# Hybrid trunk layer of DeltaNet, gated linear attention and forgetting attention heads

A Trainium2 kernel in Tile, and a series of changes to it. Each change is traced through the code, then its result is given.

The kernel projects 16 meta rows and 512 tokens through weights that `load_half` streams in halves, each split into `hi` and `lo` F32R parts for TensorE. DeltaNet heads run in two groups of three (`dn_keys`, `dn_inverse`, `dn_values`, `dn_queries`, `dn_mix`), then come linear-attention pairs and softmax heads in `fox_head`, and last an output projection with a final norm. The `inproj` projections accumulate in the `psb` banks, while transposes and small products use `psm`; SBUF scratch comes from tagged slots such as `row` (seven buffers), `t15` and `six`. Tile derives the semaphores from tile accesses and gives each tag's slots out in code order. Added NoSync edges (`waits`, `sooner`, `later`, `paced`) pin chosen instructions to positions in the lists `splits`, `heads_` and `order`.

## The inputs

The reference program's inputs, by name, type and shape:

~~~text
x: float32 [1, 512, 2048]
meta_tokens: float32 [16, 2048]
norm_w: float32 [1, 2048]
w_in: float32 [1, 2048, 7585]
conv_w: float32 [1, 4, 2304]
a_log: float32 [1, 6]
dt_bias: float32 [1, 6]
dn_norm_w: float32 [1, 128]
w_gk2: float32 [1, 16, 320]
b_gk: float32 [1, 320]
gla_norm_w: float32 [1, 128]
b_f: float32 [1, 5]
w_out: float32 [1, 2048, 2048]
final_norm_w: float32 [2048]
~~~

## The kernel

This version passes the check below. Parts that the changes do not touch are left out, as marked.

~~~python
from contextlib import ExitStack
import concourse.bass as bass
import concourse.tile as tile
from concourse import mybir
from concourse._compat import with_exitstack
from concourse.masks import make_identity
F32 = mybir.dt.float32
F32R = mybir.dt.float32r
I32 = mybir.dt.int32
U8 = mybir.dt.uint8
BF16 = mybir.dt.bfloat16
AF = mybir.ActivationFunctionType
ALU = mybir.AluOpType
PSUM = bass.MemoryType.PSUM
DRAM = bass.MemoryType.DRAM
P = 128
D = 2048
KT = D // P
NM = 16
S = 512
T = NM + S
HT = T // 2
NB = S // P
EPS = 1e-6
H = 3
NN = NB * H
BIG = 1e30
LOW = -87.0
DN_HEADS, GLA_HEADS, FOX_HEADS = 6, 5, 5
SH = 10
NF = 4
NK = 8
H1 = 1
SKIP = 1
# ... lines 35 to 38 left out
    def run(start, n):
        return list(range(start, start + n))
# ... lines 41 to 43 left out
    def add(key, cols):
        name[key] = len(blocks)
        blocks.append(cols)
# ... lines 47 to 66 left out
GATE_COLS, COLS, BLOCK_OF = _cols()
NBLK = len(COLS) // P
@with_exitstack
def tile_hybrid_trunk(ctx, tc, xT, x_first, w_first, xtok, mtok, w_gate, w_in, w_out, w_dn, consts, lmask, fin_w, out, dbg=None):
# ... lines 71 to 73 left out
    pool = lambda n, b, **kw: ctx.enter_context(tc.tile_pool(name=n, bufs=b, **kw))
# ... lines 75 to 82 left out
    def row(name, dt=F32):
        return wk.tile([P, 3 + T], dt, tag="row", bufs=7, name=name)
    def t15(name, shape=(P, H, P), dt=F32):
        return wk.tile(list(shape), dt, tag="t15", bufs=6, name=name)
    V, A, G, PE = nc.vector, nc.scalar, nc.gpsimd, nc.tensor
    A.preload_act_table_set("natural_log_exp_and_others")
    def dump(name, ap):
        if name in dbg:
            nc.sync.dma_start(out=dbg[name], in_=ap)
    ident = cst.tile([P, P], F32, name="ident")
# ... lines 93 to 95 left out
    eps_c = cst.tile([P, 1], F32, name="eps_c")
    G.memset(eps_c, EPS)
    zero_c = cst.tile([P, 1], F32, name="zero_c")
    G.memset(zero_c, 0.0)
    cpk = cst.tile([P, 101], F32, name="cpk")
# ... lines 101 to 103 left out
    gsc = cst.tile([P, T], BF16, name="gsc")
# ... lines 105 to 107 left out
    lmk = cst.tile([P, 6, 64], U8, name="lmk")
    dnws = cst.tile([P, 1], F32, name="dnws")
    def more_constants():
        lm32 = wk.tile([P, 6, 64], I32, tag="t15", bufs=6, name="lm32")
        nc.sync.dma_start(out=cpk[:, 16:], in_=consts[:, 16:101])
        nc.sync.dma_start(out=lm32, in_=lmask)
        V.tensor_copy(lmk, lm32)
        V.tensor_scalar_mul(dnws, dnw, float(P) ** -0.5)
    raws = []
    def load_half(src, name, raw=None):
        if raw is None:
            raw = wp.tile([P, 1024], F32, tag="raw", name=f"raw{name}")
        ring.append(nc.sync.dma_start(out=raw, in_=src).ins)
        if moves:
            x = nc.sync.dma_start(**moves.pop(0)).ins
            tc.add_manual_dep(x, ring[-1].name, mybir.DependencyInfo(
                mybir.DependencyClass.NoSync, mybir.DependencyReason.DATA), reason="ring")
            ring.append(x)
        hi = wp.tile([P, 1024], F32R, tag="hi", name=f"whi{name}")
        lo = wp.tile([P, 1024], F32R, tag="lo", name=f"wlo{name}")
# ... lines 128 to 137 left out
    def split(raw, hi, lo):
        with tc.high_priority(offset=1000000):
            pace[0] = A.copy(hi, raw).ins
            pace[1] = V.tensor_tensor(out=lo, in0=raw, in1=hi.bitcast(F32), op=ALU.subtract).ins
            splits.append(pace[1])
            heads_.append(pace[0])
    pace, splits, heads_, waits = [None, None], [], [], []
    def paced(*ins):
        for x in ins:
            tc.add_manual_dep(x.ins, pace[x.ins.engine == pace[1].engine].name, mybir.DependencyInfo(
                mybir.DependencyClass.NoSync, mybir.DependencyReason.DATA), reason="paced")
    def raw_rows(src, name):
        raw = row(f"raw{name}")[:, : src.shape[-1]]
        nc.sync.dma_start(out=raw, in_=src)
        return raw, name
    def split_rows(raw, name):
        n = raw.shape[-1]
        both = six.tile([P, 2, 512], F32R, tag="six", name=f"w{name}")
        hi, lo = both[:, 0, :n], both[:, 1, :n]
        split(raw, hi, lo)
        return hi, lo
    def part(name, n=512):
        return hp.tile([P, T], F32R, tag="x", name=name)[:, :n]
    order, later, sooner = [], [], []
    PLACE = {
        "pss00": (('gv', 3), 72),
        "pss01": (('gk', 2), 2),
        "pss02": (('gk', 2), 26),
        "pss03": (('gk', 2), 46),
        "pg00": (('gk', 2), 76),
        "pss10": (('fv', 0), 8),
        "pss11": (('fv', 0), 46),
# ... lines 170 to 175 left out
    }
    def behind(mm, n):
        later.append((mm.ins, len(order) + n))
    head = {}
    def place(tile, mm):
        if tile in PLACE:
            key, n = PLACE.pop(tile)
            later.append((mm.ins, (key, n)))
    xh, xl = [], []
    rstd = cst.tile([P, T], F32, name="rstd")
# ... lines 186 to 194 left out
    def inproj_begin(key, meta=True, first=0):
        b = BLOCK_OF[key]
        n = (T - first) // 2
        parts = [(first, n), (first + n, n)] if meta else [(NM, S)]
        ps = [psb.tile([P, 512], F32, tag="b", name=f"pp{b}_{i}") for i in range(len(parts))]
        return b, ps, parts
    done = {}
    def inproj(key, meta=True, first=0):
        if key not in done:
            b, ps, parts = inproj_begin(key, meta, first)
            head[key] = len(order)
            for half in range(2):
                inproj_part(ps, parts, 8 * half, 8, *load_half(w_in[b, half], f"{b}_{half}"))
            done[key] = [(p_[:, :n], t0, n) for p_, (t0, n) in zip(ps, parts)]
        return done.pop(key)
    xs, raws_first = {}, {}
    def fetch_w(k):
        raws_first[k] = raw_rows(w_first[k], f"f{k}")
    def fetch_x(c):
        if c == 0:
            t = six.tile([P, 2, T + KT], F32, tag="six", name="xs0")
# ... lines 216 to 221 left out
        xs[c] = six.tile([P, 2, T], F32, tag="six", name=f"xs{c}")
# ... lines 223 to 225 left out
    def load_x(k):
# ... lines 227 to 232 left out
        if k == 0:
            raw, name = raws_first[0]
            both = six.tile([P, 2, 512], F32R, tag="six", name=f"w{name}")
# ... lines 236 to 245 left out
    pw = psm.tile([P, 512], F32, tag="m", name="warm")
# ... lines 247 to 263 left out
    ssq = wk.tile([P, 5, 2], F32, tag="ssq", bufs=1, name="ssq")
    rsc = wk.tile([P, 5], F32, tag="rsc", bufs=1, name="rsc")
    G.memset(ssq, 1.0)
    for b in range(5):
        r = NM if b == 4 else P
        for c in range(2):
            t = wp.tile([P, 1024], F32, tag=("raw", "hi", "lo")[(2 * b + c) % 3], name=f"xt{b}{c}")
# ... lines 271 to 276 left out
    pr = [psm.tile([P, 512], F32, tag="m", name=f"pr{a}") for a in range(2)]
# ... lines 278 to 282 left out
    wgr = wp.tile([P, 1024], F32, tag="raw", name="rawgate")
    nc.sync.dma_start(out=wgr, in_=w_gate)
    wg = []
    for i, tag in enumerate(("hi", "lo")):
        w3 = wp.tile([P, 8, P], F32R, tag=tag, name=f"wg{i}")
# ... lines 288 to 291 left out
    def evac(parts, dst, off=0, rows=slice(0, P), scale=None):
        for p_, t0, n in parts:
            o = dst[rows, off + t0 : off + t0 + n]
            if scale is None:
                V.tensor_tensor(out=o, in0=p_[rows], in1=rstd[rows, t0 : t0 + n], op=ALU.mult)
            else:
                V.scalar_tensor_tensor(out=o, in0=p_[rows], scalar=scale, in1=rstd[rows, t0 : t0 + n],
                                       op0=ALU.mult, op1=ALU.mult)
    maxes = []
    def silu(dst, src, name):
        n = src.shape[-1]
        t = row(f"st{name}")[:, :T]
        t = t[:, :n]
        maxes.append(G.tensor_scalar_max(t, src, LOW).ins)
        A.activation(t, t, AF.Exp, scale=-1.0)
        A.activation(t, t, AF.Ln, bias=1.0)
        A.activation(t, t, AF.Exp, scale=-1.0)
        V.tensor_tensor(out=dst, in0=src, in1=t, op=ALU.mult)
    zs, triples = {}, {}
    def z_slot(kind, h):
        if (kind, h // 3) not in triples:
            triples[kind, h // 3] = six.tile([P, 3, T], F32, tag="six", name=f"zs{kind}{h // 3}")
        return triples[kind, h // 3][:, h % 3, :S]
# ... lines 315 to 334 left out
    pgate = [psm.tile([P, 512], F32, tag="m", name=f"pgate{a}") for a in range(2)]
# ... lines 336 to 346 left out
    gcn = six.tile([P, T + 384], F32R, tag="six", name="gcn")
# ... lines 348 to 358 left out
    gw = six.tile([P, 3, T], F32, tag="six", name="gw")
    scm, gt, ga = gw[:, 0], gw[:, 1], gw[:, 2]
    gd = drp.tile([17, T], F32, name="gd")
    gcol = cst.tile([P, 5, 17], F32, name="gcol")
    def gates():
        esc = cst.tile([P, 1], F32, name="esc")
# ... lines 365 to 376 left out
        pt = psm.tile([P, 512], F32, tag="m", name="ptg")
        for b in range(NB):
            PE.transpose(pt[:, b * P : (b + 1) * P], ga[:, NM + b * P : NM + (b + 1) * P], ident)
        ptm = psm.tile([P, 512], F32, tag="m", name="ptgm")
# ... lines 381 to 385 left out
    KC = NK * P
    PAIRS = [(h, *b) for h in range(H1, FOX_HEADS) for b in (("fk", "fq"), ("fv", "fz"))][SKIP:]
    ti = drp.tile([len(PAIRS), 4, P, KC], F32, name="ti")
    tw = drp.tile([SH // 2, 4, P, 1024], F32, name="tw")
    zd = drp.tile([DN_HEADS + GLA_HEADS + FOX_HEADS - 1, P, S], F32, name="zd")
    def steps_of(jobs):
        for out_, in_ in jobs:
            if ("pair", 0) in head:
                for s in (slice(0, 64), slice(64, P)):
                    x = G.dma_start(out=out_[s], in_=in_[s], accum_op=ALU.add, max_dma_last_dim=2048)
                    tc.add_manual_dep(x.ins, pace[1].name, mybir.DependencyInfo(
# ... lines 397 to 401 left out
    def in_jobs(n):
        h, one, two = PAIRS[n]
        w = lambda key, half: w_in[BLOCK_OF[key, h], half][:, :KC]
        o = [ti[n, i] for i in range(4)]
        return [[(o[0], w(two, 0)), (o[2], w(one, 0)), (o[1], w(one, 0)), (o[3], w(one, 1))],
                [(o[0], w(two, 1)), (o[2], w(two, 0))], [(o[1], o[0])], [(o[3], o[1])]]
    def out_jobs(j):
        w = lambda i, J: w_dn[J, 2 * j + i]
        o = [tw[j, i] for i in range(4)]
        return [[(o[0], w(0, 1)), (o[2], w(1, 1)), (o[1], w(1, 1)), (o[3], w(1, 0))],
                [(o[0], w(0, 0)), (o[2], w(0, 1))], [(o[1], o[0])], [(o[3], o[1])]]
    def jobs(*groups):
        for g_ in groups:
            moves.extend(dict(out=o, in_=i) for o, i in g_[0])
        for st in range(1, 4):
            for g_ in groups:
                chores.append(steps_of(g_[st]))
    xt_ = {}
    XLATE = {2: 1, 4: 2, 5: 3}
    def x_sums(ks):
        three = {}
        for k in ks:
            three[k] = six.tile([P, 3, T], F32R, tag="six", name=f"t_{k}")
            V.memset(three[k][:, 0, 0:1].bitcast(F32), 0.0)
        for k in ks:
# ... lines 427 to 433 left out
            if k in XLATE:
                waits.append((x.ins, len(heads_) + XLATE[k], heads_))
            for i, (n, x, w, less) in enumerate((("t1", x12, w1, x11), ("t2", x22, w2, x12), ("t4", x21, w2, x22))):
                hi, lo = xt_[n, k] = o3[:, i, :HT], o3[:, i, HT:]
                y = V.scalar_tensor_tensor(out=x, in0=x, scalar=w, in1=less, op0=ALU.mult, op1=ALU.subtract)
                if k in XLATE and i == 0:
                    waits.append((y.ins, len(splits) + XLATE[k], splits))
                A.activation(hi, x, AF.Copy, scale=-1.0)
                V.scalar_tensor_tensor(out=lo, in0=x, scalar=-1.0, in1=hi.bitcast(F32), op0=ALU.mult,
                                       op1=ALU.subtract)
    def x_last():
        for k in range(NK):
# ... lines 446 to 451 left out
            tc.add_manual_dep(x.ins, kqs[-1].name, mybir.DependencyInfo(
# ... lines 453 to 456 left out
    def inproj_pair(n, c1, c2, each=None):
        h, one, two = PAIRS[n]
        b1, b2 = BLOCK_OF[one, h], BLOCK_OF[two, h]
        bank = lambda i: psb.tile([P, 512], F32, tag="b", name=f"pp{b1}_{i}")
        lo_, hi_, dead = slice(0, HT), slice(HT, T), slice(NM, HT)
        def product(p_, src, xx, first=False, cols=slice(0, HT)):
            third[0] += 1
            hi, lo = load_half(src, f"{b1}_{len(order)}", raws[0] if third[0] % 3 == 0 and 0 < n and h < FOX_HEADS - 1 else None)
# ... lines 465 to 516 left out
    def quarters():
        for j in pairs:
            a, b = (zs[heads[2 * j + i]] for i in range(2))
            raw[j] = dict(a11=a[:, t0], a12=b[:, t0], a21=a[:, t1], a22=b[:, t1], s1=zr[j][:, 2, :256], s3=a[:, t1])
    def first_sums():
        for r in raw.values():
            paced(V.tensor_tensor(out=r["s1"], in0=r["a22"], in1=r["a21"], op=ALU.subtract),
                  V.tensor_tensor(out=r["s3"], in0=r["a11"], in1=r["a21"], op=ALU.subtract))
    def bsl(b):
        return slice(NM + b * P, NM + (b + 1) * P)
    inverse = {}
    def dn_keys(g):
        st = {}
        hs = range(H * g, H * g + H)
        kT = six.tile([P, H, T], F32, tag="six", name=f"kT{g}")
        def decays():
            gb = six.tile([P, H, T], F32, tag="six", name=f"gb{g}")
            nc.scalar.dma_start(out=gb, in_=gd[6 + H * g : 6 + H * g + H, :].partition_broadcast(P))
            return gb
# ... lines 536 to 539 left out
        kd = six.tile([P, NN, P], F32, tag="six", name=f"kd{g}")
        at = six.tile([P, NN, P], F32, tag="six", name=f"at{g}")
        an = six.tile([P, NN, P], F32, tag="six", name=f"an{g}")
        sk = wk.tile([P, 5, H], F32, tag="sk", name=f"sk{g}")
        kdm = t15(f"kdm{g}")
        G.memset(kdm, 0.0)
        anm = wk.tile([NM, H, NM], F32, tag="anm", bufs=1, name=f"anm{g}")
        atm = wk.tile([NM, H, NM], F32, tag="atm", bufs=1, name=f"atm{g}")
        cols = wk.tile([P, 4 * 5 * H + 1], F32, tag="cols", name=f"cols{g}")
# ... lines 549 to 551 left out
        for b in (4, 0, 1, 2, 3):
            r = NM if b == 4 else P
            ts = slice(0, NM) if b == 4 else bsl(b)
            pk = psm.tile([P, 512], F32, tag="m", name=f"pk{g}{b}")
            for j in range(H):
                PE.transpose(pk[:r, j * P : (j + 1) * P], kT[:, j, ts], ident)
            for j in range(H):
                sq = wk.tile([P, P], BF16, tag="sq", name=f"sqk{g}{b}{j}")
                A.activation(sq[:r], pk[:r, j * P : (j + 1) * P], AF.Square, accum_out=sk[:r, b, j : j + 1])
            e = at[:, b * H : b * H + H, :] if b < 4 else atm
            with tc.issue_after(inverse[g - 1]) if g else ExitStack():
                for j in range(H):
                    x = V.tensor_scalar(e[:r, j, :], gb[:r, j, ts], gcl(b, j), 0.0, ALU.subtract, ALU.min)
                    if g == 0:
                        tc.add_manual_dep(x.ins, splits[-1].name, mybir.DependencyInfo(
# ... lines 567 to 587 left out
        for b in (4, 0, 1, 2, 3):
            r = NM if b == 4 else P
            ts = slice(0, NM) if b == 4 else bsl(b)
            pg = psm.tile([P, 512], F32, tag="m", name=f"pg{g}{b}")
# ... lines 592 to 598 left out
            for j in range(H):
                dst = an[:, b * H + j, :] if b < 4 else anm[:, j, :]
                V.scalar_tensor_tensor(out=dst, in0=pg[:r, j * r : (j + 1) * r], scalar=nb2[:r, b, j : j + 1],
                                       in1=e2[:r, j, :r], op0=ALU.mult, op1=ALU.mult)
        st.update(kT=kT, kd=kd, at=at, an=an, kdm=kdm, anm=anm, br=br, nbg=nbg, brm=cols[:, 20 * H :])
        return st
    def dn_inverse(g, st):
        an, anm = st["an"], st["anm"]
        ab_ = six.tile([NN * 4 + H, 1280], F32, tag="six", name=f"ab{g}")
        ab, ot = ab_[:, :1024], ab_[:, 1024:]
        G.memset(ab, 0.0)
        scr = drp.tile([NN * 4, 1024], F32, tag="scr", name=f"scr{g}", bufs=2)
# ... lines 611 to 614 left out
        scm_ = drp.tile([NM, H, NM], F32, tag="scm", name=f"scmeta{g}", bufs=2)
# ... lines 616 to 620 left out
        G.memset(ab[:, 0:1024:33], 1.0)
        a3 = ab.rearrange("p (a c) -> p a c", a=32)
        for j in range(1, 31):
            m = 31 - j
            t3 = ot[:, : m * j].rearrange("p (a c) -> p a c", a=m)
            x = V.tensor_tensor(out=t3, in0=a3[:, j + 1 :, j : j + 1].to_broadcast([NN * 4 + H, m, j]),
                                in1=a3[:, j : j + 1, 0:j].to_broadcast([NN * 4 + H, m, j]), op=ALU.mult)
            if g == 1 and j == 1:
                waits.append((x.ins, len(splits) + 2, splits))
            V.tensor_tensor(out=a3[:, j + 1 :, 0:j], in0=a3[:, j + 1 :, 0:j], in1=t3, op=ALU.add)
        sc2 = drp.tile([NN * 4, 1024], F32, tag="sc2", name=f"sc2{g}", bufs=2)
        sc3 = drp.tile([H, 1024], F32, tag="sc3", name=f"sc3{g}", bufs=2)
        nc.scalar.dma_start(out=sc2, in_=ab[: NN * 4])
        nc.scalar.dma_start(out=sc3, in_=ab[NN * 4 :])
        iv = six.tile([P, 4, NN, 32], F32, tag="six", name=f"iv{g}")
# ... lines 636 to 640 left out
        G.memset(um, 0.0)
        for o, x in (*((um[32 * j : 32 * j + 32, 32 * j : 32 * j + 32], xm[:, j]) for j in range(H)),
                     (uc.rearrange("p n c -> p (n c)"), xc.rearrange("p n c -> p (n c)"))):
            waits.append((V.transpose(o, x).ins, len(splits) + SP[g], splits))
        pm = psm.tile([P, NN, 32], F32, tag="m", name=f"pm{g}")
        for n in range(NN):
            for q in range(2):
                lo_, hi_ = slice(64 * q, 64 * q + 32), slice(64 * q + 32, 64 * q + 64)
                mm = PE.matmul(pm[lo_, n, :], an[hi_, n, lo_], uc[hi_, n, :], start=True, stop=True)
                if n + q == 0:
                    behind(mm, PM[g])
        for q in range(2):
            A.copy(m1[64 * q : 64 * q + 32], pm[64 * q : 64 * q + 32])
        pl = psm.tile([P, NN, 32], F32, tag="m", name=f"pl{g}")
        for n in range(NN):
            for q in range(2):
                lo_, hi_ = slice(64 * q, 64 * q + 32), slice(64 * q + 32, 64 * q + 64)
                mm = PE.matmul(pl[lo_, n, :], xc[lo_, n, :], m1[lo_, n, :], start=True, stop=True)
                if n + q == 0:
                    behind(mm, PM[g] + (26, 38)[g])
        for q in range(2):
            A.copy(l1[64 * q : 64 * q + 32], pl[64 * q : 64 * q + 32])
        uf = six.tile([P, NN, P], F32, tag="six", name=f"uf{g}")
        G.memset(uf, 0.0)
        for r in range(4):
            s = slice(32 * r, 32 * r + 32)
            x = A.copy(uf[s, :, s], uc[s])
            if g == 1:
                waits.append((x.ins, len(splits) + SP[g] + 1, heads_))
        for q in range(2):
            V.tensor_copy(uf[64 * q : 64 * q + 32, :, 64 * q + 32 : 64 * q + 64], l1[64 * q : 64 * q + 32])
        b64 = t15(f"b64{g}", (P, 6, 64))
        G.memset(b64, 0.0)
        for q in range(2):
            nsl = slice(q * 6, q * 6 + 6)
            for rr in (0, 32):
                x = V.tensor_copy(b64[64 * q + rr : 64 * q + rr + 32, :, rr : rr + 32], xc[rr : rr + 32, nsl])
                waits.append((x.ins, len(splits) + SP[g], splits))
            V.transpose(b64[64 * q + 32 : 64 * q + 64, :, 0:32], l1[:32, nsl])
        pn = psm.tile([P, 6, 64], F32, tag="m", name=f"pn{g}")
        for n in range(6):
            for q in range(2):
                mm = PE.matmul(pn[64 * q : 64 * q + 64, n, :], an[64:128, 6 * q + n, 0:64],
                               uf[64:128, 6 * q + n, 64:128], start=True, stop=True)
                if g + n + q == 0:
                    behind(mm, PM[g] + 80)
        m2 = t15(f"m2{g}", (P, 6, 64))
        A.copy(m2, pn)
        pu = [psm.tile([64, 6, 64], F32, tag="m", name=f"pu{g}{q}") for q in range(2)]
# ... lines 690 to 693 left out
        for q in range(2):
            inverse[g] = V.tensor_copy(uf[0:64, q * 6 : q * 6 + 6, 64:128], pu[q]).ins
        st.update(um=um, uf=uf)
    def dn_values(g, st):
        vp = six.tile([P, NN, P], F32, tag="six", name=f"vp{g}")
# ... lines 699 to 704 left out
        V.tensor_copy(fold[:, 1:], fold[:, 0].unsqueeze(1).to_broadcast([P, 3, 32]))
        st["fold"] = vpm3[:, 2]
        br = st["br"]
        brm = st["brm"]
        G.memset(brm, 0.0)
        for j in range(H):
            V.tensor_copy(brm[32 * j : 32 * j + NM], br[:NM, 4, j : j + 1])
        for j in range(H):
            h = H * g + j
            v = row(f"v{h}")[:, :T]
            conv_silu(("dv", h), 12 + h, v)
            pv = psm.tile([P, 512], F32, tag="m", name=f"pv{h}")
            for b in range(NB):
# ... lines 718 to 721 left out
        pv2 = psm.tile([P, 512], F32, tag="m", name=f"pvm{g}")
        PE.transpose(pv2[:, :P], vms, ident)
        V.tensor_scalar_mul(vpm, pv2[:, :P], brm)
        st.update(vp=vp, vpm=vpm)
    def dn_queries(g, st):
        qT = six.tile([P, H, T], F32, tag="six", name=f"qT{g}")
        for j in range(H):
            conv_silu(("dq", H * g + j), H * g + j, qT[:, j], meta=False)
        st["qT"] = qT
    def dn_mix(g, st):
        kT, kd, at, uf, qT, vp = (st[k] for k in ("kT", "kd", "at", "uf", "qT", "vp"))
        br, nbg = st["br"], st["nbg"]
        py = psm.tile([P, 512], F32, tag="m", name=f"pym{g}")
        PE.matmul(py[:, :P], st["um"], st["vpm"], start=True, stop=True)
        ym = t15(f"ym{g}", (P, P))
        A.copy(ym, py[:, :P])
        p0 = psm.tile([P, 512], F32, tag="m", name=f"ps0{g}")
        for j in range(H):
            PE.matmul(p0[:, j * P : (j + 1) * P], st["kdm"][:, j, :], ym, start=True, stop=True)
        sst = t15(f"s0{g}")
        A.copy(sst, p0[:, : H * P].rearrange("p (h d) -> p h d", h=H))
        sq_ = wk.tile([P, NB, H], F32, tag="sqq", name=f"sqq{g}")
        so_ = wk.tile([P, NB, H], F32, tag="soo", name=f"soo{g}")
        f_ = wk.tile([P, 2, NB, H], F32, tag="ff", name=f"ff{g}")
        egs, egls, ons = {}, {}, {}
        def query_sums():
            sums = wk.tile([P, H, 16], F32, tag="qsum", bufs=1, name=f"qsum{g}")
            for j in range(H):
                t = row(f"qs{H * g + j}")[:, :S]
                V.transpose(t, qT[:, j, NM:])
                G.tensor_tensor(out=t, in0=t, in1=t, op=ALU.mult)
                V.reduce_sum(sums[:, j], t.rearrange("p (m b) -> p m b", b=32), axis=mybir.AxisListType.X)
            pq = psm.tile([P, 512], F32, tag="m", name=f"pq{g}")
            PE.matmul(pq[:, : 16 * H], st["fold"], sums.rearrange("p h m -> p (h m)"),
                      start=True, stop=True)
            for i in range(4):
                r = slice(32 * i, 32 * i + 32)
                A.copy(sq_[r], pq[r, : 16 * H].rearrange("p (h b i) -> p b h i", h=H, i=4)[:, :, :, i])
            A.activation(f_[:, 0], sq_, AF.Ln, bias=eps_c)
            A.activation(f_[:, 1], f_[:, 0], AF.Exp, scale=-1.0)
        def gated(b):
            pt = psm.tile([P, 512], F32, tag="m", name=f"pt{g}{b}")
            for j in range(H):
                PE.transpose(pt[:, j * P : (j + 1) * P], ons[b][:, j, :], ident)
            for j in range(H):
                o = zs["dz", H * g + j][:, b * P : (b + 1) * P]
                V.scalar_tensor_tensor(out=o, in0=pt[:, j * P : (j + 1) * P], scalar=dnws[:, 0:1], in1=o,
                                       op0=ALU.mult, op1=ALU.mult)
        def soon(mm, b, i):
            if g == 1:
                sooner.append((mm.ins, MIX + 62 * b + (0, 22, 42)[i]))
        def late(mm, b, i):
            if g == 1:
                later.append((mm.ins, (("gv", 1), MIX + 62 * b + (0, 17, 36)[i])))
        def scores(b):
            ts = bsl(b)
            p1 = psm.tile([P, 512], F32, tag="m", name=f"pa{g}{b}")
            for j in range(H):
                PE.matmul(p1[:, j * P : (j + 1) * P], kT[:, j, ts], qT[:, j, ts], start=True, stop=True)
            atb = at[:, b * H : b * H + H, :]
            V.tensor_tensor(out=atb, in0=p1[:, : H * P].rearrange("p (h d) -> p h d", h=H), in1=atb, op=ALU.mult)
# ... lines 783 to 785 left out
            egl = wk.tile([P, H], F32, tag="egl", name=f"egl{g}{b}")
            V.tensor_copy(egl, eg[:, :, P - 1])
            G.tensor_tensor(out=eg, in0=eg, in1=qT[:, :, ts], op=ALU.mult)
            egs[b], egls[b] = eg, egl
        scores(0)
        for b in range(NB):
            ts, eg, egl = bsl(b), egs[b], egls[b]
            pk = psm.tile([P, 512], F32, tag="m", name=f"pks{g}{b}")
            for j in range(H):
                mm = PE.matmul(pk[:, j * P : (j + 1) * P], kT[:, j, ts], sst[:, j, :], start=True, stop=True)
            soon(mm, b, 0)
            z = t15(f"zz{g}{b}")
            for j in range(H):
                V.scalar_tensor_tensor(out=z[:, j, :], in0=pk[:, j * P : (j + 1) * P], scalar=nbg[:, b, j : j + 1],
                                       in1=vp[:, b * H + j, :], op0=ALU.mult, op1=ALU.add)
            py = psm.tile([P, 512], F32, tag="m", name=f"py{g}{b}")
            for j in range(H):
                mm = PE.matmul(py[:, j * P : (j + 1) * P], uf[:, b * H + j, :], z[:, j, :], start=True, stop=True)
                if j == 0:
                    late(mm, b, 1)
            soon(mm, b, 1)
            y = t15(f"y{g}{b}")
            A.copy(y, py[:, : H * P].rearrange("p (h d) -> p h d", h=H))
            if b == 0:
                query_sums()
            if b < NB - 1:
                pn = psm.tile([P, 512], F32, tag="m", name=f"psn{g}{b}")
# ... lines 813 to 824 left out
            po = psm.tile([P, 512], F32, tag="m", name=f"po{g}{b}")
            for j in range(H):
                pj = po[:, j * P : (j + 1) * P]
                PE.matmul(pj, at[:, b * H + j, :], y[:, j, :], start=True, stop=False)
                PE.matmul(pj, eg[:, j, :], sst[:, j, :], start=False, stop=True)
            for j in range(H):
                sq = wk.tile([P, P], BF16, tag="sq", name=f"sqo{g}{b}{j}")
# ... lines 832 to 844 left out
    def tok_values(parts, name, v, t512, t16):
        evac(parts, v)
        pv = psm.tile([P, 512], F32, tag="m", name=f"pv{name}")
# ... lines 848 to 850 left out
        pw = psm.tile([P, 512], F32, tag="m", name=f"pw{name}")
# ... lines 852 to 854 left out
    def gla_pair(p):
        R = P if p < 2 else 64
        ne = 2 if p < 2 else 1
        qk = six.tile([P, 3, T], F32, tag="six", name=f"gqk{p}")
        kT, qT, gc = qk[:R, 0], qk[:R, 1], qk[:R, 2]
        kparts = inproj(("gk", p))
        evac(kparts, qk[:, 0], rows=slice(0, R))
        if p < 2:
            evac(inproj(("gq", p), meta=False), qk[:, 1], scale=0.125)
        else:
            evac(kparts, qk[:, 1], rows=slice(64, P), scale=0.125)
            nc.scalar.dma_start(out=qT, in_=qk[64:, 1])
        vt3 = six.tile([P, 3, T], F32, tag="six", name=f"gvt{p}")
# ... lines 868 to 878 left out
        for a in range(2):
            pg = psm.tile([P, 512], F32, tag="m", name=f"pgk{p}{a}")
# ... lines 881 to 888 left out
        SC = 1.0 / 16.0
# ... lines 890 to 894 left out
        def masked(i, n):
            return lmk[:, i, :].unsqueeze(1).to_broadcast([P, n, 64])
# ... lines 897 to 915 left out
        for ri, run in enumerate(runs):
# ... lines 917 to 920 left out
            pss = [psm.tile([P, 512], F32, tag="m", name=f"pss{p}{ri}{e}") for e in range(ne)]
# ... lines 922 to 956 left out
        pk = psm.tile([P, 512], F32, tag="m", name=f"pkd{p}")
# ... lines 958 to 961 left out
        dm = wk.tile([P, NM], F32, tag="gdm", name=f"gdm{p}")[:R]
# ... lines 963 to 965 left out
        pm = psm.tile([P, 512], F32, tag="m", name=f"pgm{p}")
# ... lines 967 to 973 left out
        eg = wk.tile([P, NB], F32, tag="geg", name=f"geg{p}")[:R]
        A.activation(eg, g4[:, :, P - 1], AF.Exp, scale=SC)
        p0 = psm.tile([P, 512], F32, tag="m", name=f"pg0{p}")
# ... lines 977 to 984 left out
        for b in range(NB - 1):
            pn = psm.tile([P, 512], F32, tag="m", name=f"pgn{p}{b}")
# ... lines 987 to 994 left out
        po = [psm.tile([P, 512], F32, tag="m", name=f"pgo{p}{e}") for e in range(ne)]
# ... lines 996 to 1007 left out
        for e in range(ne):
            f = wk.tile([P, NB], F32, tag="gso", name=f"gso{p}{e}")
            for b in range(NB):
                sq = wk.tile([P, P], BF16, tag="sq", name=f"gsq{p}{b}{e}")
# ... lines 1012 to 1017 left out
            pt = psm.tile([P, 512], F32, tag="m", name=f"pgt{p}{e}")
# ... lines 1019 to 1029 left out
    def claim(h):
        for n in ("vf", "zfz"):
            first_[n] = row(f"{n}{h}")[:, :T]
            V.memset(first_[n][:, 0:1], 0.0)
    def fetch(i):
        if i < 14 - SH:
            if i % 3 == 0:
                zrow.append(six.tile([P, 3, S], F32, tag="six", name=f"zp{i}"))
            paced(nc.sync.dma_start(out=zrow[-1][:, i % 3], in_=zd[SH + i]))
    def fox_head(h):
        if h not in ahead_:
            ahead_[h] = six.tile([P, 3, T], F32, tag="six", name=f"fqk{h}")
        qk = tiles[h] = ahead_.pop(h)
        kT, cb, qT = (qk[:, i] for i in range(3))
        def values(v):
            pv = psm.tile([P, 512], F32, tag="m", name=f"pvf{h}")
# ... lines 1046 to 1051 left out
            pw = psm.tile([P, 512], F32, tag="m", name=f"pwf{h}")
# ... lines 1053 to 1056 left out
        if h < H1:
            evac(inproj(("fk", h)), kT)
            v = row(f"vf{h}")[:, :T]
            evac(inproj(("fv", h)), v)
            x_sums(XSUM.get(3, ()))
            evac(inproj(("fq", h), meta=False), qT, scale=float(P) ** -0.5)
        else:
            n = 2 * (h - H1) - SKIP
            if n >= 0:
                inproj_pair(n, kT, qT)
                G.tensor_tensor(out=kT, in0=kT, in1=rstd, op=ALU.mult)
                V.scalar_tensor_tensor(out=qT[:, NM:], in0=qT[:, NM:], scalar=float(P) ** -0.5, in1=rstd[:, NM:],
                                       op0=ALU.mult, op1=ALU.mult)
            v, zr = first_.pop("vf"), first_.pop("zfz")
# ... lines 1071 to 1073 left out
        if h + 1 < FOX_HEADS:
            ahead_[h + 1] = six.tile([P, 3, T], F32, tag="six", name=f"fqk{h + 1}")
            V.memset(ahead_[h + 1][:, 1, 0:1], 0.0)
        if h < H1:
            raws.append(six.tile([P, 1024], F32, tag="six", name="raw3"))
            V.memset(raws[0][:, 0:1], 0.0)
            gate_z("fz", h)
            evac(inproj(("fk", H1)), ahead_[H1][:, 0])
            evac(inproj(("fq", H1), meta=False), ahead_[H1][:, 2], scale=float(P) ** -0.5)
            x_last()
            claim(h + 1)
# ... lines 1085 to 1096 left out
        hi, lo = (six.tile([P, 3, T], F32R, tag="six", name=f"fp{n}{h}") for n in ("hi", "lo"))
        for t in (hi, lo):
            V.memset(t[:, 0, 0:1].bitcast(F32), 0.0)
        for b in range(NB):
            m = NM + b * P
            ts = bsl(b)
            pa = psm.tile([P, 512], F32, tag="m", name=f"pfa{h}{b}")
            pd = psm.tile([P, 512], F32, tag="m", name=f"pfd{h}{b}")
            PE.matmul(pa[:, :m], qT[:, ts], kT[:, :m], start=True, stop=True)
            PE.matmul(pd[:, :P], qT[:, ts], kT[:, ts], start=True, stop=True)
            pr = row(f"fp{h}{b}")[:, :T]
            sm = wk.tile([P, 4], F32, tag="fsm", name=f"fsm{h}{b}")
            V.tensor_tensor_reduce(out=pr[:, :m], in0=pa[:, :m], in1=cb[:, :m], scale=1.0, scalar=-3e38,
                                   op0=ALU.subtract, op1=ALU.max, accum_out=sm[:, 0:1])
            V.tensor_tensor_reduce(out=pr[:, m : m + P], in0=pd[:, :P], in1=cm[:, b] if b < 3 else c4[:, 3],
                                    scale=1.0, scalar=sm[:, 0:1],
                                   op0=ALU.subtract, op1=ALU.max, accum_out=sm[:, 1:2])
            V.tensor_scalar_mul(sm[:, 2:3], sm[:, 1:2], -1.0)
            A.activation(pr[:, : m + P], pr[:, : m + P], AF.Exp, bias=sm[:, 2:3], accum_out=sm[:, 3:4])
            V.reciprocal(sm[:, 0:1], sm[:, 3:4])
            V.tensor_scalar_mul(mt[:, b, 0], pr[:, :NM], sm[:, 0:1])
            V.scalar_tensor_tensor(out=mt[:, b, 1], in0=pr[:, :NM], scalar=sm[:, 0:1],
                                   in1=mt[:, b, 0].bitcast(F32), op0=ALU.mult, op1=ALU.subtract)
            V.tensor_scalar_mul(pr[:, NM : m + P], pr[:, NM : m + P], sm[:, 0:1])
            px = psm.tile([P, 512], F32, tag="m", name=f"pfx{h}{b}")
            for jb in range(b + 1):
                mm = PE.transpose(px[:, jb * P : (jb + 1) * P], pr[:, NM + jb * P : NM + (jb + 1) * P], ident)
                place(f"pfx{h}{b}", mm)
            n = min(b + 1, 3)
            x, bs = px[:, : n * P].rearrange("p (j t) -> p j t", j=n), slice(b * P, (b + 1) * P)
# ... lines 1127 to 1130 left out
            if b == 1:
# ... lines 1132 to 1136 left out
                if h >= H1:
                    silu(z, z, f"fz{h}")
        pm = row(f"ptm{h}", dt=F32R)[:, :S]
        G.tensor_copy(pm, zero_c.to_broadcast([P, S]))
        if h < H1:
            z = row(f"zf{h}")[:, :S]
            nc.scalar.dma_start(out=z, in_=zd[DN_HEADS + GLA_HEADS + h])
        pw = psm.tile([P, 512], F32, tag="m", name=f"pfw{h}")
# ... lines 1145 to 1149 left out
        po = psm.tile([P, 512], F32, tag="m", name=f"pfo{h}")
        for jb in range(3):
            js, qs = slice(jb * P, (jb + 1) * P), slice(jb * P, S)
            for i, (v_, p_) in enumerate(((vhi, hi), (vhi, lo), (vlo, hi))):
                PE.matmul(po[:, qs], v_[:, js], p_[:, jb, qs], start=(jb + i == 0), stop=False)
        PE.matmul(po[:, 3 * P :], v3, p3, start=False, stop=False)
        PE.matmul(po, vm, pm, start=False, stop=True)
        V.tensor_tensor(out=z, in0=po[:, :512], in1=z, op=ALU.mult)
        if h < FOX_HEADS - 1:
            nc.sync.dma_start(out=zd[DN_HEADS + GLA_HEADS + h], in_=z)
    AHEAD = {(0, -1): (0.55, (-1, -2, -3, -4, -5, -6, -7), (0, 1, 2, 3, 4)), ("f", 1): (0.26,)}
    XSUM = {1: (0, 1, 2), 2: (3, 4, 5), 3: (6, 7)}
    MIX = 10
    PM, SP = (308, 340), (8, 11)
    def ahead(g, i):
        for n in AHEAD.get((g, i), ()):
            if isinstance(n, tuple):
                jobs(*[in_jobs(-k - 1) if k < 0 else out_jobs(k) for k in n])
            else:
                rate[0] = n
    for g in range(2):
        for h in range(max(NF, H * g), H * g + H):
            gate_z("dz", h)
        ahead(g, -1)
        st = dn_keys(g)
        ahead(g, 0)
        dn_values(g, st)
        ahead(g, 1)
        dn_queries(g, st)
        ahead(g, 2)
        dn_inverse(g, st)
# ... lines 1181 to 1189 left out
    kq = [six.tile([P, 3 * S], F32, tag="six", name=f"kq{i}") for i in range(2)]
# ... lines 1191 to 1206 left out
    for x, n, list_ in waits:
        tc.add_manual_dep(x, list_[n].name, mybir.DependencyInfo(
            mybir.DependencyClass.NoSync, mybir.DependencyReason.DATA), reason="behind")
    for mm, n in sooner:
        tc.add_manual_dep(order[head["gv", 1] + n], mm.name, mybir.DependencyInfo(
# ... lines 1212 to 1216 left out
    def load_zr():
        for i in range(SH):
            if i % 2 == 0:
                zr.append(six.tile([P, 3, S], F32, tag="six", name=f"zr{i // 2}"))
            zs[heads[i]] = zr[i // 2][:, i % 2]
            nc.sync.dma_start(out=zs[heads[i]], in_=zd[i])
    plain = heads[SH:]
    NP = len(plain)
    EARLY, LAST = NP - 2, NP - 6
# ... lines 1226 to 1239 left out
    def operand(n):
        for j in pairs:
            t, r = part(f"{n}_{j}"), raw[j][n]
            paced(A.copy(t[:, t0], r), sub(t[:, t1], r, t[:, t0].bitcast(F32)))
            ops[n, j] = [t[:, t0], t[:, t1]]
    CUT = 256
    acc, wl = {}, {}
    free = []
    def begin(tb, cc, load=True):
        if cc == 0:
            acc[tb, cc] = part(f"acc{tb}").bitcast(F32)
        elif not free:
            t = six.tile([P, 3, 512], F32, tag="six", name=f"accs{len(acc)}")
# ... lines 1253 to 1255 left out
        if load:
            x = nc.sync.dma_start(out=acc[tb, cc], in_=xtok[tb * P : (tb + 1) * P, cc * 512 : (cc + 1) * 512])
            tc.add_manual_dep(x.ins, ring[-1].name, mybir.DependencyInfo(
                mybir.DependencyClass.NoSync, mybir.DependencyReason.DATA), reason="ring")
    def mms(p_, o, w, s, first, last):
        for n, (o_, w_) in enumerate(((o[0], w[0]), (o[0], w[1]), (o[1], w[0]))):
            mm = PE.matmul(p_, o_[:, s], w_, start=(first and n == 0), stop=(last and n == 2), skip_group_check=True)
            order.append(mm.ins)
    halves = lambda w: [[t[:, j * 512 : (j + 1) * 512] for t in w] for j in range(2)]
    def load_last(kp):
        raw = wp.tile([P, 1024], F32, tag="raw", name=f"rawl{kp}")
        nc.sync.dma_start(out=raw, in_=w_out[3, kp])
        for j in range(2):
# ... lines 1269 to 1271 left out
            for a, b in zip(pace, befores):
                tc.add_manual_dep(a, b.name, mybir.DependencyInfo(
                    mybir.DependencyClass.NoSync, mybir.DependencyReason.DATA), reason="ring")
            wl[2 * kp + j] = hi, lo
    def add(tb, cc, p_, c=slice(0, 512), op=ALU.add):
        a = acc[tb, cc][:, c]
        return V.tensor_tensor(out=a, in0=a, in1=p_[:, c], op=op)
    ss = wk.tile([P, 4, 5], F32, tag="fss", bufs=1, name="fss")
    rr = wk.tile([P, 5], F32, tag="frs", bufs=1, name="frs")
    def square(tb, cc, c=slice(0, 512), n=0):
        sq = row(f"sqf{tb}{cc}{n}")
        A.activation(sq[:, c], acc[tb, cc][:, c], AF.Square, accum_out=ss[:, tb, cc + n : cc + n + 1])
    def weigh(tb, cc):
        return G.tensor_tensor(out=acc[tb, cc], in0=acc[tb, cc], in1=fw[cc], op=ALU.mult)
    def run(pa, cc, kp, first, last):
        w = halves(load_half(w_out[cc, kp], f"o{cc}_{kp}"))
        for j in range(2):
            for tb in range(4):
                mms(pa[tb], oparts[2 * kp + j], w[j], slice(tb * P, (tb + 1) * P), first and j == 0, last and j == 1)
    def banks(where, name):
        if where is psb:
            return [psb.tile([P, 512], F32, tag="b", name=f"{name}{k}") for k in range(4)]
        return [psm.tile([P, 512], F32, tag="m", name=f"{name}{k}") for k in range(4)]
    def differences():
        for j in pairs:
            r = raw[j]
            paced(V.scalar_tensor_tensor(out=r["a11"], in0=r["s1"], scalar=-1.0, in1=r["a11"], op0=ALU.mult,
                                         op1=ALU.subtract))
            r["s2"] = r["a11"]
# ... lines 1301 to 1330 left out
    for mm, n in later:
        n = head[n[0]] + n[1] if isinstance(n, tuple) else n
        tc.add_manual_dep(mm, order[n].name, mybir.DependencyInfo(
# ... lines 1334 to 1338 left out
    def load_s(src, name):
# ... lines 1340 to 1342 left out
        raw = six.tile([P, 1024], F32, tag="six", name=f"raw{name}")
        x = nc.sync.dma_start(out=raw, in_=src).ins
        hi, lo = (six.tile([P, 1024], F32R, tag="six", name=f"w{i}{name}") for i in ("hi", "lo"))
        befores = [ring[-1], *pace]
        split(raw, hi, lo)
        for a, b in zip((x, *pace), befores):
            tc.add_manual_dep(a, b.name, mybir.DependencyInfo(
# ... lines 1350 to 1352 left out
    def product(p_, n, weights, first, last):
        for j in pairs:
            w = halves(load_s(weights(j), f"{n}{j}"))
            if j == 2:
                flush()
            for k in range(4):
                tb, c = k // 2, k % 2
                mms(p_[k], ops[n, j], w[c], slice(tb * P, (tb + 1) * P), first and j == 0, last and j == pairs[-1])
    taken = []
    def take(*a):
        taken.append(a)
    def flush():
        while taken:
            p_, h, J = taken.pop(0)
            for k in range(4):
                paced(add(2 * h + k // 2, 2 * J + k % 2, p_[k], op=ALU.subtract if J else ALU.add))
# ... lines 1369 to 1407 left out
    for cc in range(3):
        for tb in range(4):
            x = weigh(tb, cc)
            tc.add_manual_dep(x.ins, marks[1 if cc == 0 and tb < 3 else 2].name, mybir.DependencyInfo(
# ... lines 1412 to 1415 left out
    for tb in range(4):
        cuts = 2 if tb == 3 else 1
        for n in range(cuts):
            c = slice(0, 512) if cuts == 1 else slice(CUT, 512) if n else slice(0, CUT)
            p_ = psm.tile([P, 512], F32, tag="m", name="pz") if n else pa[tb]
# ... lines 1421 to 1424 left out
            for y in scaled if n < 1 else [r]:
                tc.add_manual_dep(*((y, x.name) if n < 1 else (x, y.name)), mybir.DependencyInfo(
# ... lines 1427 to 1456 left out
def _layout(x, meta_tokens, norm_w, w_in, conv_w, a_log, dt_bias, dn_norm_w, w_gk2, b_gk,
            gla_norm_w, b_f, w_out, final_norm_w):
    import numpy as np
    c = np.ascontiguousarray
    f = np.float32
    x, w_in, w_out = (np.asarray(a) for a in (x, w_in, w_out))
    xt = np.concatenate([np.asarray(meta_tokens), x[0]], 0).T.reshape(KT, P, T)
    wz = np.concatenate([w_in[0], np.zeros((D, 1), f)], 1)
    wg = wz[:, np.asarray(GATE_COLS)].reshape(KT, P, 64).transpose(1, 0, 2).reshape(P, 1024)
    wz = wz[:, np.asarray(COLS)].reshape(2, 8, P, NBLK, P)
    wo = w_out[0].reshape(16, P, D)[[*range(11, 11 + 0), *range(SH, 11), *range(11 + 0, 16)]]
    wo = wo.reshape((16 - SH) // 2, 2, P, 4, 512)
    wd = w_out[0][: SH * P].reshape(SH, P, 2, 1024)
    z6, z5 = np.zeros(6, f), np.zeros(5, f)
    one6, one5 = np.ones(6, f), np.ones(5, f)
    misc = np.zeros((P, 8), f)
    misc[R0:R1, :6] = np.stack([np.concatenate([z6, np.asarray(dt_bias)[0], np.asarray(b_f)[0]]),
                            np.concatenate([one6, -one6, one5]),
                            np.concatenate([z6, np.asarray(a_log)[0], z5]),
                            np.concatenate([-3e38 * one6, -110.0 * one6, -3e38 * one5]),
                            np.concatenate([z6, one6, z5]), np.concatenate([z6, z6, one5])], 1)
    j, i = np.arange(P)[:, None] % 64, np.arange(64)[None, :]
    lm = np.stack([(j // (2 * s) == i // (2 * s)) & (j // s % 2 == 0) & (i // s % 2 == 1)
                   for s in (16, 8, 4, 2, 1)] + [j == i], 1).astype(np.int32)
    gk = np.zeros((P, 320), f)
    gk[:16] = gk[16:32] = gk[32:48] = np.asarray(w_gk2)[0]
    misc[:16, 7] = misc[16:32, 6] = misc[32:48, 7] = 1
    misc[16:32, 7] = -1
    consts = np.concatenate([
        np.asarray(norm_w)[0].reshape(KT, P).T,
        np.asarray(conv_w)[0].reshape(4, 18, P).transpose(2, 1, 0).reshape(P, 72),
        misc, np.asarray(dn_norm_w)[0][:, None], np.asarray(gla_norm_w)[0][:, None],
        np.concatenate([np.asarray(b_gk)[0], np.zeros(64, f)]).reshape(3, P).T, gk], 1)
    return {
        "xT": c(xt.transpose(1, 0, 2)),
        "x_first": c(np.concatenate([xt[0], np.asarray(norm_w)[0].reshape(KT, P).T], 1)),
        "w_first": c(wz[:, :, :, [BLOCK_OF["dz", h] for h in range(NF)]].reshape(KT, P, NF * P)),
        "xtok": c(x[0]),
        "mtok": c(np.asarray(meta_tokens)),
        "w_gate": c(wg), "w_in": c(wz.transpose(3, 0, 2, 1, 4).reshape(NBLK, 2, P, 1024)),
        "w_out": c(wo.transpose(3, 0, 2, 1, 4).reshape(4, (16 - SH) // 2, P, 1024)),
        "w_dn": c(wd.transpose(2, 0, 1, 3)),
        "consts": c(consts), "lmask": c(lm), "fin_w": c(np.asarray(final_norm_w)),
    }
def kernel(**inputs):
    import concourse.bacc as bacc
    from concourse.bass_utils import run_bass_kernel_spmd
    arrays = _layout(**inputs)
    nc = bacc.Bacc("TRN2", target_bir_lowering=False, num_devices=1)
    args = {n: nc.dram_tensor(f"in_{n}", a.shape, mybir.dt.from_np(a.dtype), kind="ExternalInput").ap()
            for n, a in arrays.items()}
    out = nc.dram_tensor("out_0", (S, D), F32, kind="ExternalOutput").ap()
# ... lines 1509 to 1513 left out
~~~

## The check

Each version is built for the chip and then run in the instruction-level simulator with its race detector on. The run must end, and the outputs must be finite and agree with the reference within bounds. A version can fail by a data race (a PSUM bank conflict among them), a semaphore race, a deadlock, NaN or inf, wrong values, a read of memory that it has not written, or a refusal by the build. The simulator fills memory that was never written with NaN and refuses most reads of bytes that still belong to an earlier tile. Tile gives a tile its slot at its first write; tiles of one tag take their slots in the order in which the code first writes them, while other ready work may be reordered; a deadlock over slots is found when the kernel is built.

## Change 1, to the kernel above

~~~diff
--- before.py
+++ after.py
@@ -1114,6 +1114,7 @@
             V.tensor_scalar_mul(sm[:, 2:3], sm[:, 1:2], -1.0)
             A.activation(pr[:, : m + P], pr[:, : m + P], AF.Exp, bias=sm[:, 2:3], accum_out=sm[:, 3:4])
             V.reciprocal(sm[:, 0:1], sm[:, 3:4])
+            V.tensor_scalar_mul(pr[:, NM : m + P], pr[:, NM : m + P], sm[:, 0:1])
             V.tensor_scalar_mul(mt[:, b, 0], pr[:, :NM], sm[:, 0:1])
             V.scalar_tensor_tensor(out=mt[:, b, 1], in0=pr[:, :NM], scalar=sm[:, 0:1],
                                    in1=mt[:, b, 0].bitcast(F32), op0=ALU.mult, op1=ALU.subtract)
~~~

The change adds, directly after `V.reciprocal`, a multiply of `pr[:, NM : m + P]` by `sm[:, 0:1]`, and leaves the existing multiply before `px` in place. Two things are to be checked: whether the two `mt` instructions still read `pr[:, :NM]` as the `Exp` activation wrote it, and whether each element of `pr[:, NM : m + P]` carries the factor `sm[:, 0:1]` exactly once when `PE.transpose` reads it.

`mt[:, b, 0]` and `mt[:, b, 1]` read `pr[:, :NM]`, columns 0 to 15. The added instruction writes `pr[:, NM : m + P]`, columns 16 and up. The two ranges share no byte, so both `mt` instructions still read what the `Exp` activation wrote, and the meta weights carry the factor once.

`sm[:, 0:1]` is the reciprocal of s, the row sum that `accum_out=sm[:, 3:4]` took over all `m + P` columns. The added line turns each token column from exp into exp/s, in place. No line writes `sm[:, 0:1]` again before the old multiply, which names the same range and the same scalar, so it turns exp/s into exp/s². Tile orders the two writes and then `PE.transpose`, so `px` receives exp/s².

The bias subtracts the row maximum, so the largest exponential is 1 and s is at least 1. A row with s = 4 passes its token weights at a quarter of their size, while its meta weights keep exp/s. Their sum in `po` scales `z` wrongly.

Verdict: it gives wrong values.

Result: the version gave wrong values.

~~~text
output 0 (1, 512, 2048): relative error 4.505e-02 (under 2e-2 is asked for); farthest at (0, 249, 1936): 0.904996395111084 for 2.1554226875305176
~~~

## Change 2, to the kernel above

~~~diff
--- before.py
+++ after.py
@@ -1117,7 +1117,6 @@
             V.tensor_scalar_mul(mt[:, b, 0], pr[:, :NM], sm[:, 0:1])
             V.scalar_tensor_tensor(out=mt[:, b, 1], in0=pr[:, :NM], scalar=sm[:, 0:1],
                                    in1=mt[:, b, 0].bitcast(F32), op0=ALU.mult, op1=ALU.subtract)
-            V.tensor_scalar_mul(pr[:, NM : m + P], pr[:, NM : m + P], sm[:, 0:1])
             px = psm.tile([P, 512], F32, tag="m", name=f"pfx{h}{b}")
             for jb in range(b + 1):
                 mm = PE.transpose(px[:, jb * P : (jb + 1) * P], pr[:, NM + jb * P : NM + (jb + 1) * P], ident)
~~~

The change removes the multiply of `pr[:, NM : m + P]` by `sm[:, 0:1]` that stood before the transposes into `px`. Two things are to be checked: whether the values transposed into `px` are divided by the row sum `sm[:, 3:4]` somewhere before `z` is written, and whether the `mt` part and the `px` part enter `po` under the same normalisation.

The token columns `pr[:, NM : m + P]` are written by the two `V.tensor_tensor_reduce` instructions and then by the `Exp` activation in place. With the multiply gone, nothing writes them again before `PE.transpose` moves them into `px` against `ident`, so `px` holds bare exponentials. The factor `sm[:, 0:1]` is one value per query partition, and after the transpose the queries run along the free axis, where a per-partition scalar cannot apply it. The kernel above divides once before `px` and is right, so no later line divides a second time. The last printed compute step, `V.tensor_tensor(out=z, in0=po[:, :512], in1=z, op=ALU.mult)`, only applies the gate.

`mt[:, b, 0]` is still `pr[:, :NM]` times `sm[:, 0:1]`, and `mt[:, b, 1]` is its remainder under the same factor. The meta part therefore enters `po` as exp/s, and the token part as exp. With the row maximum subtracted, s is at least 1, so a row with s = 4 has token weights four times too large beside correct meta weights. `z` and the output carry that error.

Verdict: it gives wrong values.

Result: the version gave wrong values.

~~~text
output 0 (1, 512, 2048): relative error 7.666e-02 (under 2e-2 is asked for); farthest at (0, 249, 396): 0.7075563073158264 for -1.5082619190216064
~~~

## Change 3, to the kernel above

~~~diff
--- before.py
+++ after.py
@@ -627,7 +627,7 @@
                                 in1=a3[:, j : j + 1, 0:j].to_broadcast([NN * 4 + H, m, j]), op=ALU.mult)
             if g == 1 and j == 1:
                 waits.append((x.ins, len(splits) + 2, splits))
-            V.tensor_tensor(out=a3[:, j + 1 :, 0:j], in0=a3[:, j + 1 :, 0:j], in1=t3, op=ALU.add)
+            st["moved"] = V.tensor_tensor(out=a3[:, j + 1 :, 0:j], in0=a3[:, j + 1 :, 0:j], in1=t3, op=ALU.add).ins
         sc2 = drp.tile([NN * 4, 1024], F32, tag="sc2", name=f"sc2{g}", bufs=2)
         sc3 = drp.tile([H, 1024], F32, tag="sc3", name=f"sc3{g}", bufs=2)
         nc.scalar.dma_start(out=sc2, in_=ab[: NN * 4])
@@ -748,7 +748,9 @@
             sums = wk.tile([P, H, 16], F32, tag="qsum", bufs=1, name=f"qsum{g}")
             for j in range(H):
                 t = row(f"qs{H * g + j}")[:, :S]
-                V.transpose(t, qT[:, j, NM:])
+                x = V.transpose(t, qT[:, j, NM:])
+                tc.add_manual_dep(x.ins, st["moved"].name, mybir.DependencyInfo(
+                    mybir.DependencyClass.NoSync, mybir.DependencyReason.DATA), reason="behind")
                 G.tensor_tensor(out=t, in0=t, in1=t, op=ALU.mult)
                 V.reduce_sum(sums[:, j], t.rearrange("p (m b) -> p m b", b=32), axis=mybir.AxisListType.X)
             pq = psm.tile([P, 512], F32, tag="m", name=f"pq{g}")
@@ -1117,7 +1119,6 @@
             V.tensor_scalar_mul(mt[:, b, 0], pr[:, :NM], sm[:, 0:1])
             V.scalar_tensor_tensor(out=mt[:, b, 1], in0=pr[:, :NM], scalar=sm[:, 0:1],
                                    in1=mt[:, b, 0].bitcast(F32), op0=ALU.mult, op1=ALU.subtract)
-            V.tensor_scalar_mul(pr[:, NM : m + P], pr[:, NM : m + P], sm[:, 0:1])
             px = psm.tile([P, 512], F32, tag="m", name=f"pfx{h}{b}")
             for jb in range(b + 1):
                 mm = PE.transpose(px[:, jb * P : (jb + 1) * P], pr[:, NM + jb * P : NM + (jb + 1) * P], ident)
~~~

The change records the last add of the `dn_inverse` loop as `st["moved"]`, orders the `query_sums` transposes after it, and removes the multiply of `pr[:, NM : m + P]` by `sm[:, 0:1]`. Two things are to be checked: whether the edge to `st["moved"]` can be met while `qs` tiles take `row` slots in turn, and whether `pr[:, NM : m + P]` is normalised before it contributes to `po`.

`st["moved"]` ends as the add of `j` = 30, a VectorE instruction that reads only `a3` and `t3`; `query_sums` feeds neither. In group 0 the loop adds no `waits` entry. In group 1 its `j` = 1 multiply stands behind `splits[len(splits) + 2]`, the first half of the second projection still to come. That split needs a slot which the first of those projections frees, and this one takes two `psb` banks at most. Earlier projections hold those banks, and their `row` tiles stand before the `qs` tiles. The edge is met, and each `qs` slot is freed by its `V.reduce_sum`.

`pr[:, NM : m + P]` is last written by the `Exp` activation, because the only multiply of that range by `sm[:, 0:1]` is deleted. `PE.transpose` therefore puts bare exponentials into `px`. Afterwards the queries lie on the free axis, out of reach of a per-partition scalar. The `mt` instructions still divide the meta columns by the row sum s, so `po` adds exp/s to exp, and token weights come out s times too large.

Verdict: it gives wrong values.

Result: the version gave wrong values.

~~~text
output 0 (1, 512, 2048): relative error 7.666e-02 (under 2e-2 is asked for); farthest at (0, 249, 396): 0.7075563073158264 for -1.508252501487732
~~~
